# A change to a kernel

A Trainium2 kernel in Tile. Each change is traced through the code before it is run; then its result is given, and at the end why.

## The inputs

From the reference program:

~~~python
D_MODEL = 1024
BATCH = 1
SEQ = 256
DEPTH = 4
N_MIXERS = 3
N_GDN = (DEPTH + 2) // 3
N_SB = (DEPTH + 1) // 3
N_DSA = DEPTH // 3
D_FF = 2816
NORM_EPS = 1e-6
ROPE_THETA = 500000.0
Q_BLOCK = 128
GDN_HEADS = 8
GDN_HEAD_DIM = 128
GDN_DIM = GDN_HEADS * GDN_HEAD_DIM
GDN_CONV = 4
GDN_CHUNK = 64
GDN_IN = 4 * GDN_DIM + 2 * GDN_HEADS
SB_HEADS = 8
SB_HEAD_DIM = 128
SB_DIM = SB_HEADS * SB_HEAD_DIM
DSA_HEADS = 8
DSA_Q_RANK = 384
DSA_KV_RANK = 256
DSA_ROPE_DIM = 32
DSA_NOPE_DIM = 96
DSA_QK_DIM = DSA_ROPE_DIM + DSA_NOPE_DIM
DSA_V_DIM = 128
DSA_IDX_HEADS = 8
DSA_IDX_DIM = 64
DSA_TOPK_MAX = 256
DSA_IN = DSA_Q_RANK + DSA_KV_RANK + DSA_ROPE_DIM + DSA_IDX_DIM + DSA_IDX_HEADS
DEPTH_2 = 2
GRID_W = 64
CTX_LEN = 256
N_SUB = 3
NA_HEADS = 8
NA_HEAD_DIM = 64
NA_KH = 8
NA_KW = 16
ML_HEADS = 4
ML_HEAD_DIM = 128
ML_CHUNK = 128
ROPE_THETA_2 = 10000.0
SG_CHUNK = 128
SG_WIDTH = 2048
SG_GROUPS = 8
NA_WIDTH = NA_HEADS * NA_HEAD_DIM
ML_WIDTH = ML_HEADS * ML_HEAD_DIM
def setup_inputs(seed=0):
    out = dict(first_inputs(seed))
    for name, value in second_inputs(seed + 1).items():
        if name != "x":
            out[name + "_2"] = value
    return out
def setup_inputs(seed=0):
    import zlib
    import numpy as np
    out = dict(_drawn_inputs(seed))
    spreads = {}
    factors = {'dsa_cq_norm': 3.309,
     'dsa_ckv_norm': 8.0,
     'dsa_kidx_norm': 3.391,
     'na_rpb_2': 47.613,
     'ml_head_g_2': 8.0,
     'sg_ln_g_2': 8.0,
     'sg_ln_b_2': 40.959,
     'sg_b_s_2': 3.888}
    for name, (base, spread) in spreads.items():
        noise = np.random.default_rng([zlib.crc32(name.encode()), seed]).standard_normal(out[name].shape)
        drawn = base * np.exp(spread * noise) if base else spread * noise
        out[name] = jnp.asarray(drawn.astype(out[name].dtype))
    for name, factor in factors.items():
        out[name] = (out[name] * factor).astype(out[name].dtype)
    return out
~~~

## The kernel

This version passes the check below. Parts that the changes do not touch are left out, as marked.

~~~python
import math
from contextlib import ExitStack, contextmanager
import numpy as np
import concourse.bacc as bacc
import concourse.bass as bass
import concourse.tile as tile
from concourse import bass_utils, mybir
F32 = mybir.dt.float32
F32R = mybir.dt.float32r
AF = mybir.ActivationFunctionType
ALU = mybir.AluOpType
AX = mybir.AxisListType
PSUM = bass.MemoryType.PSUM
D = 1024
NT = 2
FF = 2816
EPS = 1e-6
NEG = -1e30
def units_of(rows, groups):
    out = []
    for cols in groups:
        width = sum(w for _, w in cols)
        nk = min(2 * (1024 // width), rows // 128)
        out.append([(k0, min(nk, rows // 128 - k0), cols)
                    for k0 in range(0, rows // 128, nk)])
    return out
def weave(main, other, every):
    n = 0
    for _ in main:
        n += 1
        if n % every == 0:
            next(other, None)
    for _ in other:
        pass
def skewed(n, *stages):
    for step in range(n + len(stages) - 1):
        for s in reversed(range(len(stages))):
            if 0 <= step - s < n:
                stages[s](step - s)
def window_bias(rpb):
    rows, width, kw = 4, 64, 16
# ... lines 42 to 50 left out
class Weights:
    def __init__(self, net, name, array, groups):
# ... lines 53 to 58 left out
        for g in self.groups:
            self.first.append(i)
            for k0, nk, cols in g:
                width = sum(w for _, w in cols)
                at = 0
                view = packed[i, :, :nk * width].reshape(128, nk, width)
                for c0, w in cols:
                    view[:, :, at:at + w] = array[k0 * 128:(k0 + nk) * 128, c0:c0 + w].reshape(
                        nk, 128, w).transpose(1, 0, 2)
                    at += w
                i += 1
        self.ap = net.input(name, packed)
class Net:
    def __init__(self, nc, inputs):
        self.nc = nc
        self.inputs = inputs
        self.arrays = {}
        self.n = 0
        self.mods = {}
        self.fresh = False
        self.background = iter(())
    def input(self, name, array):
        array = np.ascontiguousarray(array)
        self.arrays[name] = array
        return self.nc.dram_tensor(name, array.shape, mybir.dt.from_np(array.dtype),
                                   kind="ExternalInput").ap()
    def start(self, tc, ctx):
        self.tc = tc
        nc = self.nc
        pool = lambda name, bufs, **k: ctx.enter_context(tc.tile_pool(name=name, bufs=bufs, **k))
        self.cp = pool("consts", 1)
        self.rawp = pool("raw", 3)
        self.hip = pool("whi", 4)
# ... lines 92 to 94 left out
        self.p1 = pool("slot1", 15)
        self.sp = pool("small", 30)
        self.gp = pool("gates", 2)
        self.mp = pool("modacc", 2)
        self.acc = pool("acc", 4, space=PSUM)
        self.cx = pool("context", 6)
        self.cx.tile([128, D], F32, name="probe", tag="cx")
        self.ps = pool("ps", 4, space=PSUM)
        i = np.arange(128)
        part, free = i[:, None], i[None, :]
        blk = np.arange(32)
        tables = {
            "ident": part == free,
            "ones": np.ones((128, 128)),
            "le": part <= free,
            "lt": part < free,
            "gt": part > free,
            "ge": part >= free,
            "ident32": part % 32 == blk[None, :],
        }
        tables["after"] = (part < free) * NEG
        tables["before"] = (part > free) * NEG
        for b in (1, 2, 4, 8, 16):
            r, c = part % 32 // b, blk[None, :] // b
            tables[f"level{b}"] = (c % 2 == 1) & (r == c - 1)
        width = sum(v.shape[1] for v in tables.values())
        src = self.input("c_tables", np.concatenate([v.astype(np.float32) for v in tables.values()], 1))
        self.tables = self.cp.tile([128, width], F32, name="tables")
        nc.sync.dma_start(self.tables, src)
        at = 0
        for k, v in tables.items():
            setattr(self, k, self.tables[:, at:at + v.shape[1]])
            at += v.shape[1]
        self.mhalf = self.cp.tile([128, 1], F32, name="mhalf")
        nc.vector.memset(self.mhalf, -0.5)
    def t4(self, shape, name="a", dtype=F32):
        return self.p4.tile(shape, dtype, name=self.uid(name), tag="s4")
    def t2(self, shape, name="b", dtype=F32):
        return self.p2.tile(shape, dtype, name=self.uid(name), tag="s2")
    def t1(self, shape, name="c", dtype=F32):
        return self.p1.tile(shape, dtype, name=self.uid(name), tag="s1")
    def ts(self, n, name="s"):
        return self.sp.tile([128, n], F32, name=self.uid(name), tag="sm")
    def bank(self, shape=(128, 512), name="p"):
        return self.ps.tile(list(shape), F32, name=self.uid(name), tag="ps")
    def uid(self, s):
        self.n += 1
        return f"{s}_{self.n}"
    def wload(self, w, g, u0=0, u1=None):
        nc = self.nc
        out = []
        for j, (k0, nk, cols) in list(enumerate(w.groups[g]))[u0:u1]:
            width = sum(c for _, c in cols)
            n = nk * width
            raw = self.rawp.tile([128, 2048], F32, name=self.uid("raw"), tag="raw")
            nc.sync.dma_start(raw[:, :n], w.ap[w.first[g] + j][:, :n])
            step = -(-nk // 2)
            for a in range(0, nk, step):
                kn = min(step, nk - a)
                hi = self.hip.tile([128, kn, width], F32R, name=self.uid("wh"), tag="wh")
                lo = self.lop.tile([128, kn, width], F32R, name=self.uid("wl"), tag="wl")
                part = raw[:, a * width:(a + kn) * width].rearrange("p (k c) -> p k c", k=kn)
                nc.scalar.activation(hi, part, AF.Copy)
                nc.vector.tensor_sub(lo, part, hi)
                out.append((k0 + a, kn, hi, lo))
        return out
    def mm3(self, out, xh, xl, wh, wl, start, stop):
        t = self.nc.tensor
        t.matmul(out, xh, wh, start=start, stop=False)
        t.matmul(out, xh, wl, start=False, stop=False)
        t.matmul(out, xl, wh, start=False, stop=stop)
    def mmk(self, outs, xts, units, c0, c1, first=True, last=True, by_tile=False):
        if by_tile:
            for out, xt in zip(outs, xts):
                self.mmk([out], [xt], units, c0, c1, first, last)
            return
        for j, (k0, nk, hi, lo) in enumerate(units):
            for k in range(nk):
                for out, (xh, xl) in zip(outs, xts):
                    self.mm3(out, xh[:, k0 + k], xl[:, k0 + k], hi[:, k, c0:c1], lo[:, k, c0:c1],
                             first and j == 0 and k == 0,
                             last and j == len(units) - 1 and k == nk - 1)
    def rstd(self, x, n, eps=EPS):
        nc = self.nc
        ss, r = self.ts(1), self.ts(1)
        junk = self.t4([128, x.shape[-1]], "junk")
        nc.scalar.activation(junk, x, AF.Square, accum_out=ss)
        nc.vector.tensor_scalar(ss, ss, 1.0 / n, eps, op0=ALU.mult, op1=ALU.add)
        nc.gpsimd.tensor_tensor(r, ss, self.mhalf, op=ALU.pow)
        return r
    def parts(self, nk, name):
        make = self.t4 if nk > 4 else self.t2
        return make([128, nk, 128], name + "h", F32R), make([128, nk, 128], name + "l", F32R)
    def split(self, hi, lo, src):
        self.nc.scalar.activation(hi, src, AF.Copy)
        self.nc.vector.tensor_sub(lo, src, hi)
    def transposed(self, x, nk, gain=None, shift=None, name="xt", into=None):
        nc = self.nc
        hi, lo = into or self.parts(nk, name)
        for k0 in range(0, nk, 4):
            kn = min(4, nk - k0)
            pt = self.bank((128, 4, 128), "pt")
            for k in range(kn):
                nc.tensor.transpose(pt[:, k], x[:, (k0 + k) * 128:(k0 + k + 1) * 128], self.ident)
            if gain is None:
                self.split(hi[:, k0:k0 + kn], lo[:, k0:k0 + kn], pt[:, :kn])
                continue
            if shift is not None:
                full = self.t2([128, 4, 128], "xg")
            for k in range(kn):
                g = gain[:, k0 + k:k0 + k + 1]
                if shift is None:
                    nc.scalar.activation(hi[:, k0 + k], pt[:, k], AF.Copy, scale=g)
                    nc.vector.scalar_tensor_tensor(lo[:, k0 + k], pt[:, k], g, hi[:, k0 + k],
                                                   op0=ALU.mult, op1=ALU.subtract)
                else:
                    b = shift[:, k0 + k:k0 + k + 1]
                    nc.scalar.activation(hi[:, k0 + k], pt[:, k], AF.Identity, scale=g, bias=b)
                    nc.vector.tensor_scalar(full[:, k], pt[:, k], g, b, op0=ALU.mult, op1=ALU.add)
                    nc.vector.tensor_sub(lo[:, k0 + k], full[:, k], hi[:, k0 + k])
        return hi, lo
    def ffn(self, x, xts, rs, wgu, wdn, residual):
        nc = self.nc
        nch = 6
        acc = self.accs()
        hts = {}
        def chunk(c):
            if c:
                for _ in range(4):
                    next(self.background, None)
            if c < 5:
                ug, uu = self.wload(wgu, 2 * c), self.wload(wgu, 2 * c + 1)
                width, g0, u0 = 512, 0, 0
            else:
                ug = uu = self.wload(wgu, 10)
                width, g0, u0 = 256, 0, 256
            sgs = []
            pgs = [self.bank() for _ in range(NT)]
            self.mmk(pgs, xts, ug, 0, 512, by_tile=c == 0)
            for t in range(NT):
                sg = self.t2([128, width], "sg")
                nc.scalar.activation(sg, pgs[t][:, :width], AF.Silu, scale=1.0 if rs is None else rs[t])
                sgs.append(sg)
            pus = [p[:, width:] for p in pgs]
            if c < 5:
                pus = [self.bank() for _ in range(NT)]
                self.mmk(pus, xts, uu, 0, 512)
            for t in range(NT):
                pu, sg = pus[t], sgs[t]
                h = self.t2([128, width], "h")
                if rs is None:
                    nc.vector.tensor_mul(h, pu, sg)
                else:
                    nc.vector.scalar_tensor_tensor(h, pu, rs[t], sg, op0=ALU.mult, op1=ALU.mult)
                hts[c, t] = self.transposed(h, width // 128, name="ht")
        def down(c, n, units, tiles=range(NT)):
            for j, (_, kn, hi, lo) in enumerate(units):
                for k in range(kn):
                    for t in tiles:
                        hh, hl = hts[c, t]
                        kt = kn * j + k
                        s = slice(512 * n, 512 * n + 512) if c == 5 else slice(0, 512)
                        self.mm3(acc[t][n], hh[:, kt], hl[:, kt], hi[:, k, s], lo[:, k, s],
                                 c == 0 and kt == 0, c == 5 and kt == 1)
        chunk(0)
        for c in range(1, nch):
            chunk(c)
            for n in range(2 if c < 5 else 1):
                down(c - 1, n, self.wload(wdn, 2 * (c - 1) + n))
        u4, u5 = self.wload(wdn, 9), self.wload(wdn, 10)
        out = []
        for t in range(NT):
            down(5, 0, u5, [t])
            down(4, 1, u4, [t])
            down(5, 1, u5, [t])
            out.append(residual(x[t], acc[t], t))
        return out
    def accs(self):
        return [[self.acc.tile([128, 512], F32, name=self.uid("acc"), tag="acc") for _ in range(2)]
                for _ in range(NT)]
    def half(self, x, acc, t):
        xn = self.t4([128, D], "x")
        for n in range(2):
# ... lines 278 to 280 left out
        return xn
    def ffn_weights(self, name, gu, down):
        groups = []
        for c in range(5):
            groups += [[(512 * c, 512)], [(FF + 512 * c, 512)]]
        groups.append([(2560, 256), (FF + 2560, 256)])
        wgu = Weights(self, name + "_gu", gu, groups)
        wdn = DownWeights(self, name + "_dn", down)
        return wgu, wdn
    def cols(self, name, rows):
        a = np.concatenate([r.reshape(-1, 128) for r in rows], 0).T
        ap = self.input(name, a)
        t = self.cp.tile([128, a.shape[1]], F32, name=name)
        self.nc.sync.dma_start(t, ap)
        return t
    def rms_ffn(self, x, gain, wgu, wdn):
        xts = [self.transposed(x[t], 8, gain) for t in range(NT)]
        rs = [self.rstd(x[t], D) for t in range(NT)]
        return self.ffn(x, xts, rs, wgu, wdn, self.half)
    def load_x(self, name, a):
        ap = self.input(name, a)
        out = []
        for t in range(NT):
            xt = self.t4([128, D], "x")
            self.nc.sync.dma_start(xt, ap[t * 128:(t + 1) * 128])
            out.append(xt)
        return out
    def normed(self, x, gain):
        xts = [self.transposed(x[t], 8, gain) for t in range(NT)]
        rs = [self.rstd(x[t], D) for t in range(NT)]
        self.fresh = True
        return rs, xts
    def project(self, w, g, xts, use, tiles=range(NT)):
        units = self.wload(w, g)
        width = sum(c for _, c in w.groups[g][0][2])
        ps = [self.acc.tile([128, width], F32, name=self.uid("pj"), tag="acc") for _ in tiles]
        self.mmk(ps, [xts[t] for t in tiles], units, 0, width, by_tile=self.fresh)
        self.fresh = False
        for t, p in zip(tiles, ps):
            use(t, p)
    def project_out(self, w, xts, x, residual):
        acc = self.accs()
        for n in range(2):
            last = len(w.groups[n])
            for u in range(0, last, 2):
                units = [(k0 % 8, *more) for k0, *more in self.wload(w, n, u, u + 2)]
                parts = [xt[u // 2] if isinstance(xt, list) else xt for xt in xts]
                self.mmk([a[n] for a in acc], parts, units, 0, 512, u == 0, u + 2 == last,
                         by_tile=n == 1 and u + 2 == last)
        return [residual(x[t], acc[t], t) for t in range(NT)]
    def full(self, x, acc, t):
        xn = self.t4([128, D], "x")
        for n in range(2):
# ... lines 334 to 336 left out
    def halves(self, name, array):
        return Weights(self, name, array, [[(c, 512)] for c in range(0, array.shape[1], 512)])
# ... lines 339 to 345 left out
    def stick_breaking(self, x, gain, w_in, w_out):
        nc = self.nc
        rs, xts = self.normed(x, gain)
        qt, kt, v = [None] * 2, [None] * 2, [None] * NT
        for t in range(NT):
            v[t] = self.t4([128, 8, 128], "v")
        def heads(g, scale):
            dst = self.t4([128, 4, 256], "qk")
            def use(t, p):
                nat = self.t2([128, 512], "nat")
                nc.scalar.activation(nat, p, AF.Copy, scale=rs[t])
                pt = self.bank((128, 4, 128), "pt")
                for h in range(4):
                    nc.tensor.transpose(pt[:, h], nat[:, h * 128:(h + 1) * 128], self.ident)
                nc.vector.tensor_scalar(dst[:, :, t * 128:(t + 1) * 128], pt, scale, None, op0=ALU.mult)
            self.project(w_in, g, xts, use)
            return dst
# ... lines 363 to 368 left out
        def breaks(g, h):
            z = self.bank((128, 384), "z")
            nc.tensor.matmul(z[:, :256], kt[g][:, h, :128], qt[g][:, h, :], start=True, stop=True)
            nc.tensor.matmul(z[:, 256:], kt[g][:, h, 128:], qt[g][:, h, 128:], start=True, stop=True)
            la, lb, lf = self.t2([128, 384], "la"), self.t2([128, 384], "lb"), self.t2([128, 384], "lf")
            first = nc.scalar.activation(la, z, AF.Abs)
            with self.table_of_log_and_exp(first):
                nc.scalar.activation(la, la, AF.Exp, scale=-1.0)
                nc.scalar.activation(la, la, AF.Ln, bias=1.0)
            nc.vector.scalar_tensor_tensor(lb, z, 0.0, la, op0=ALU.min, op1=ALU.subtract)
            nc.vector.tensor_sub(lf, lb, z)
            nc.vector.tensor_mul(diag(lf), diag(lf), earlier)
            logs[g, h] = lb, lf
        def weights(g, h):
            lb, lf = logs[g, h]
            s = self.bank((128, 384), "sfx")
            nc.tensor.matmul(s[:, :256], self.gt, lf[:, :256], start=True, stop=False)
            nc.tensor.matmul(s[:, 128:256], self.ones, lf[:, 256:], start=False, stop=True)
            nc.tensor.matmul(s[:, 256:], self.gt, lf[:, 256:], start=True, stop=True)
            nc.vector.tensor_add(lb, s, lb)
            nc.scalar.activation(lb, lb, AF.Exp)
            nc.vector.tensor_mul(diag(lb), diag(lb), earlier)
            att[g, h] = lb
        def attend(g, h):
            o = self.bank((128, 256), "o")
            hs, lb = 4 * g + h, att[g, h]
            nc.tensor.matmul(o, v[0][:, hs, :], lb[:, :256], start=True, stop=False)
            nc.tensor.matmul(o[:, 128:], v[1][:, hs, :], lb[:, 256:], start=False, stop=True)
            for t in range(NT):
                hi, lo = ots[t]
                self.split(hi[:, hs], lo[:, hs], o[:, t * 128:(t + 1) * 128])
        def values(g):
            def use(t, p):
                nc.scalar.activation(v[t][:, 4 * g:4 * g + 4].rearrange("p a b -> p (a b)"), p,
                                     AF.Copy, scale=rs[t])
            self.project(w_in, 4 + g, xts, use)
        for g in range(2):
            qt[g] = heads(g, 128 ** -0.5)
            kt[g] = heads(2 + g, 1.0)
            skewed(4, lambda h: breaks(g, h), lambda h: weights(g, h))
        for g in range(2):
            values(g)
            for h in range(4):
                attend(g, h)
        return self.project_out(w_out, ots, x, self.full)
    def gdn(self, x, gain, j):
        nc, inp = self.nc, self.inputs
        H = 8
        w_in = Weights(self, f"gdn_in{j}", inp["gdn_w_in"][j],
# ... lines 418 to 424 left out
        rs, xts = self.normed(x, gain)
        ba = self.t1([128, NT, 16], "ba")
        def gates(t, p):
            nc.vector.tensor_scalar(ba[:, t], p, rs[t], None, op0=ALU.mult)
# ... lines 429 to 468 left out
        def conv_group(g6, table, g2=None, which=0):
            nat = [self.t2([128, 512], "nat") for _ in range(NT)]
            def use(t, p):
                nc.scalar.activation(nat[t], p, AF.Copy, scale=rs[t])
            self.project(w_in, g6, xts, use)
            ys = []
            for pr in range(2):
                pt = self.bank((128, 2, 256), "pt")
                for c in range(2):
                    for t in range(NT):
                        nc.tensor.transpose(pt[:, c, t * 128:(t + 1) * 128],
                                            nat[t][:, (2 * pr + c) * 128:(2 * pr + c + 1) * 128], self.ident)
                y = self.t2([128, 2, 256], "y")
                for c in range(2):
                    taps = conv[:, 4 * g6 + 2 * pr + c, :]
                    nc.scalar.activation(y[:, c], pt[:, c], AF.Copy, scale=taps[:, 3:4])
                    for s in range(1, 4):
                        nc.vector.scalar_tensor_tensor(y[:, c, s:], pt[:, c, :256 - s], taps[:, 3 - s:4 - s],
                                                       y[:, c, s:], op0=ALU.mult, op1=ALU.add)
                with self.tc.issue_after(table.ins):
                    if g2 is None:
                        nc.scalar.activation(y, y, AF.Silu)
                    else:
                        for t in range(NT):
                            nc.scalar.activation(kq[t][g2][:, 2 * pr:2 * pr + 2, which, :],
                                                 y[:, :, t * 128:(t + 1) * 128], AF.Silu)
                ys.append(y)
            return ys
        nrm = self.t1([128, 2, NT, H], "nrm")
        inv_nk = self.ts(16)
        def squares(g2, which):
            pn = self.bank((128, NT, 4), "pn")
            for t in range(NT):
                sq = self.t2([128, 4, 128], "sq")
                nc.scalar.activation(sq, kq[t][g2][:, :, which, :], AF.Square)
                for c in range(4):
                    nc.tensor.matmul(pn[:, t, c:c + 1], sq[:, c], self.ones[:, :1], start=True, stop=True)
            sc = 128.0 if which else 1.0
            n = nrm[:, which, :, 4 * g2:4 * g2 + 4]
            nc.vector.tensor_scalar(n, pn, sc, sc * EPS, op0=ALU.mult, op1=ALU.add)
            if not which:
                nc.vector.tensor_copy(bt(inv_nk)[:, :, 4 * g2:4 * g2 + 4], n)
            nc.gpsimd.tensor_tensor(n, n, self.mhalf[:, :, None].to_broadcast([128, NT, 4]), op=ALU.pow)
            if not which:
                i = bt(inv_nk)[:, :, 4 * g2:4 * g2 + 4]
                nc.vector.tensor_mul(i, i, n)
# ... lines 515 to 519 left out
        def products(g2):
            g4 = slice(4 * g2, 4 * g2 + 4)
            nk = nrm[:, 0, :, g4]
            nc.vector.tensor_mul(bt(bn)[:, :, g4], bt(beta)[:, :, g4], nk)
            nc.vector.tensor_mul(bt(bnn)[:, :, g4], bt(bn)[:, :, g4], nk)
            for t in range(NT):
                nc.vector.tensor_mul(lt_[t][:, g4], lt_[t][:, g4],
                                     bt(bnn)[:, t, g4, None].to_broadcast([128, 4, 128]))
                nc.vector.tensor_mul(qm[t][:, g4], qm[t][:, g4],
                                     nk[:, t, :, None].to_broadcast([128, 4, 128]))
            for pr in range(2):
                for t in range(NT):
                    kp = kq[t][g2][:, 2 * pr:2 * pr + 2]
                    pk = self.bank((128, 2, 2, 128), "pk")
                    for c in range(2):
                        nc.tensor.matmul(pk[:, c], kp[:, c, 0, :], kp[:, c], start=True, stop=True)
                    hs = slice(4 * g2 + 2 * pr, 4 * g2 + 2 * pr + 2)
                    nc.vector.tensor_mul(lt_[t][:, hs], pk[:, :, 0], lt_[t][:, hs])
                    nc.vector.tensor_mul(qm[t][:, hs], pk[:, :, 1], qm[t][:, hs])
            nc.vector.tensor_mul(ed[:, g4], ed[:, g4], nk[:, 0])
            pt = self.bank((128, 4, 128), "pt")
            for c in range(4):
                nc.tensor.transpose(pt[:, c], kq[0][g2][:, c, 0, :], self.ident)
            nc.vector.tensor_mul(kd[:, g4], pt, ed[:, g4, None].to_broadcast([128, 4, 128]))
        for g2 in range(2):
            conv_group(2 + g2, e_last, g2, 0)
            squares(g2, 0)
            conv_group(g2, e_last, g2, 1)
            squares(g2, 1)
            products(g2)
        vn = [self.t4([128, H, 128], "vn") for _ in range(NT)]
        zs = [self.t4([128, H, 128], "z") for _ in range(NT)]
        def rest():
            for g2 in range(2):
                ys = conv_group(4 + g2, e_last)
                yield
                for t in range(NT):
                    pt = self.bank((128, 4, 128), "pt")
                    for c in range(4):
                        nc.tensor.transpose(pt[:, c], ys[c // 2][:, c % 2, t * 128:(t + 1) * 128], self.ident)
                    nc.vector.tensor_mul(vn[t][:, 4 * g2:4 * g2 + 4], pt, inv_nk[
                        :, 8 * t + 4 * g2:8 * t + 4 * g2 + 4, None].to_broadcast([128, 4, 128]))
                yield
            for g2 in range(2):
                def use(t, p):
                    zt = zs[t][:, 4 * g2:4 * g2 + 4]
                    with self.tc.issue_after(e_last.ins):
                        nc.scalar.activation(flat(zt), p, AF.Silu, scale=rs[t])
                    nc.vector.tensor_mul(zt, zt, norm[:, None, :].to_broadcast([128, 4, 128]))
                self.project(w_in, 6 + g2, xts, use)
                yield
        weave(self.inverses(lt_), rest(), 2)
        wide4 = lambda a: a[:, :, None].to_broadcast([128, 4, 128])
        state = self.t4([128, H, 128], "state")
        inv = us = lt_
        os_ = vn
        key = lambda h, t, which: kq[t][h // 4][:, h % 4, which, :]
        for t in range(NT):
            for n in range(2):
                hs = slice(4 * n, 4 * n + 4)
                rhs = vn[t]
                if t:
                    ks = self.bank((128, 4, 128), "ks")
                    for h in range(4 * n, 4 * n + 4):
                        nc.tensor.matmul(ks[:, h % 4], key(h, t, 0), state[:, h], start=True, stop=True)
                    rhs = self.t2([128, 4, 128], "r")
# ... lines 586 to 627 left out
    def inverses(self, lts):
        nc = self.nc
        H = 8
# ... lines 631 to 633 left out
        def tiles(out, lhs, rhs):
            for h in range(H):
                for q in quads:
                    nc.tensor.matmul(out[q, h], lhs[q, h], rhs[q, h], start=True, stop=True)
        def flipped(u):
            t = small("t32")
            nc.vector.transpose(t.rearrange("p a b -> p (a b)"), u.rearrange("p a b -> p (a b)"))
            return t
# ... lines 642 to 711 left out
    def dsa(self, x, gain):
        nc, inp = self.nc, self.inputs
        H, TOPK = 8, 64
# ... lines 715 to 729 left out
        rs, xts = self.normed(x, gain)
        def rotate(dst, src, t, half, at):
            n = src.shape[1]
            b = lambda a: a[:, None, :].to_broadcast([128, n, half])
# ... lines 734 to 766 left out
        def queries(t, p):
            nc.scalar.activation(cq[t], p, AF.Copy, scale=rs[t])
            rq[t] = self.rstd(cq[t], 384)
            cqts[t] = self.transposed(cq[t], 3, gains[:, 0:3], name="cq")
# ... lines 771 to 814 left out
        def qi_src(qi):
            c = self.t1([128, H, 16], "qis")
            nc.vector.tensor_copy(c, qi[:, :, :16])
            return c
# ... lines 819 to 821 left out
        kt = [self.t4([128, 4, 256], "kt") for _ in range(2)]
# ... lines 823 to 845 left out
            def use(t, p):
                nc.scalar.activation(v[t][:, 4 * g:4 * g + 4].rearrange("p a b -> p (a b)"), p,
                                     AF.Copy, scale=rkv[t])
# ... lines 849 to 874 left out
        def attend(h):
            p = probs[h]
            o = self.bank((128, 256), "o")
            nc.tensor.matmul(o, v[0][:, h], p[:, 0:2].rearrange("p a b -> p (a b)"), start=True, stop=False)
            nc.tensor.matmul(o[:, 128:], v[1][:, h], p[:, 2], start=False, stop=True)
            for t in range(NT):
                hi, lo = ots[t]
                self.split(hi[:, h], lo[:, h], o[:, t * 128:(t + 1) * 128])
        def selections():
            for t in range(NT):
                yield from select(t)
        def heads():
            for make in (head_queries, head_keys, head_values):
                for g in range(2):
                    make(g)
                    yield
        weave(heads(), selections(), 1)
        skewed(H, scores, flips, attend)
        return self.project_out(w_out, ots, x, self.full)
    def first_block(self, x):
        inp = self.inputs
        self.background = self.modulation()
        for i in range(4):
            kind, j = i % 3, i // 3
            gains = self.cols(f"gains{i}", [inp["ffn1_norm"][i], inp["mix_norm"][i], inp["ffn2_norm"][i]])
            before = self.ffn_weights(f"ffn1_{i}", inp["ffn1_w_gu"][i], inp["ffn1_w_down"][i])
            x = self.rms_ffn(x, gains[:, :8], *before)
            gain = gains[:, 8:16]
            if kind == 0:
                x = self.gdn(x, gain, j)
            elif kind == 1:
                x = self.stick_breaking(x, gain, self.halves("sb_in", inp["sb_w_in"][j]),
                                        self.halves("sb_out", inp["sb_w_out"][j]))
            else:
                x = self.dsa(x, gain)
            after = self.ffn_weights(f"ffn2_{i}", inp["ffn2_w_gu"][i], inp["ffn2_w_down"][i])
            x = self.rms_ffn(x, gains[:, 16:], *after)
        return self.final(x, "final_norm")
    def cols_input(self, name, array):
        ap = self.input(name, array)
        t = self.cp.tile(list(array.shape), F32, name=name)
        self.nc.sync.dma_start(t, ap)
        return t
    def modulation(self):
        nc, inp = self.nc, self.inputs
        cond = self.cols_input("cond", np.concatenate(
            [inp["c_2"].reshape(8, 128).T, inp["c_ctx_2"].reshape(8, 128).T], 1))
        nc.scalar.activation(cond, cond, AF.Silu)
        yield
        for l in range(2):
            w = Weights(self, f"w_mod{l}", inp["w_mod_2"][l], [[(c, 512)] for c in range(0, 9216, 512)])
            b = self.cols_input(f"b_mod{l}", np.concatenate(
                [inp["b_mod_2"][l].reshape(72, 128).T, inp["norm_g_2"][l].reshape(24, 128).T], 1))
            terms = {0: 9, 1: 0 if l else 5}
            for m in terms:
                if terms[m]:
                    self.mods[l, m] = self.cp.tile([128, 72], F32, name=f"mod{l}{m}")
            sums = {}
            def finish(m, j, n):
                out = self.mods[l, m][:, 24 * j:24 * j + 8 * n]
                p = self.bank((128, 24))[:, :8 * n]
                for q in range(4):
                    nc.tensor.matmul(p[32 * q:32 * q + 32], self.ident32,
                                     sums[m].rearrange("p (c q) -> p q c", q=4)[:, q, :8 * n],
                                     start=True, stop=True)
                nc.vector.tensor_add(out, p, b[:, 24 * j:24 * j + 8 * n])
                s = out[:, 8:16]
                nc.vector.scalar_tensor_tensor(s, s, 1.0, b[:, 72 + 8 * j:80 + 8 * j],
                                               op0=ALU.add, op1=ALU.mult)
            for term in range(9):
                who = [m for m in terms if term < terms[m]]
                if term % 3 == 0:
                    for m in who:
                        sums[m] = self.mp.tile([128, 96], F32, name=self.uid("msum"), tag="ms", bufs=3)
                for n in range(2):
                    accs = [self.mp.tile([128, 512], F32, name=self.uid("ma"), tag="ma") for _ in who]
                    for u, (k0, nk, _) in enumerate(w.groups[2 * term + n]):
                        for a in range(0, nk, 2):
                            raw = self.gp.tile([128, 2, 512], F32, name=self.uid("mr"), tag="gate")
                            nc.sync.dma_start(raw, w.ap[w.first[2 * term + n] + u][
                                :, a * 512:a * 512 + 1024].rearrange("p (k c) -> p k c", k=2))
                            for m, acc in zip(who, accs):
                                for k in range(2):
                                    c = cond[:, 8 * m + k0 + a + k:8 * m + k0 + a + k + 1]
                                    if k0 + a + k == 0:
                                        nc.vector.tensor_scalar(acc, raw[:, k], c, None, op0=ALU.mult)
                                    else:
                                        nc.vector.scalar_tensor_tensor(acc, raw[:, k], c, acc,
                                                                       op0=ALU.mult, op1=ALU.add)
                            yield
                    for m, acc in zip(who, accs):
                        flip = self.mp.tile([128, 512], F32, name=self.uid("mf"), tag="mf", bufs=1)
                        nc.vector.transpose(flip, acc)
                        at = 16 * (term % 3 * 2 + n)
                        nc.vector.tensor_reduce(sums[m][:, at:at + 16],
                                                flip.rearrange("p (b j) -> p b j", j=32), axis=AX.X, op=ALU.add)
                for m in who:
                    if term % 3 == 2 or term == terms[m] - 1:
                        finish(m, term // 3, term % 3 + 1)
    def gate_rows(self, l, m, j):
        nc = self.nc
        col = self.mods[l, m][:, 24 * j + 16:24 * j + 24]
        out = self.gp.tile([128, D], F32, name=self.uid("gate"), tag="gate")
        for n in range(2):
            d = self.t2([128, 4, 128], "dg")
            nc.vector.tensor_mul(d, self.ident[:, None, :].to_broadcast([128, 4, 128]),
                                 col[:, 4 * n:4 * n + 4, None].to_broadcast([128, 4, 128]))
            p = self.bank()
            nc.tensor.matmul(p, self.ones, d.rearrange("p a b -> p (a b)"), start=True, stop=True)
            nc.scalar.activation(out[:, 512 * n:512 * n + 512], p, AF.Copy, scale=1.0 if j == 1 else 0.5)
        return out
    def modulated(self, x, l, m, j):
        xts = []
        for t in range(NT):
            r = self.rstd(x[t], D)
            xs = self.t4([128, D], "xs")
            self.nc.vector.tensor_scalar(xs, x[t], r, None, op0=ALU.mult)
            mod = self.mods[l, m][:, 24 * j:24 * j + 16]
            xts.append(self.transposed(xs, 8, mod[:, 8:], mod[:, :8]))
        return xts
    def gated(self, l, m, j):
        gate = self.gate_rows(l, m, j)
        def residual(x, acc, t):
            xn = self.t4([128, D], "x")
            for n in range(2):
                s = slice(n * 512, n * 512 + 512)
                self.nc.vector.tensor_mul(xn[:, s], acc[n], gate[:, s])
                self.nc.vector.tensor_add(xn[:, s], xn[:, s], x[:, s])
            return xn
        return residual
    def modulated_ffn(self, x, l, m, j, weights):
        xts = self.modulated(x, l, m, j)
        return self.ffn(x, xts, None, *weights, self.gated(l, m, j))
    def second_block(self, x):
        nc, inp = self.nc, self.inputs
        fw = {(l, i): self.ffn_weights(f"ffn_2_{l}{i}", inp["ffn_w_in_2"][l, i], inp["ffn_w_out_2"][l, i])
              for l in range(2) for i in range(2)}
        for _ in self.background:
            pass
        xc = self.load_x("ctx", inp["ctx_2"][0])
        xc = self.modulated_ffn(xc, 0, 1, 0, fw[0, 0])
        mw = self.even_weights()
        ctx = self.even_context(xc, mw)
        x = self.modulated_ffn(x, 0, 0, 0, fw[0, 0])
        x = self.even_mixer(x, ctx, mw)
        x = self.modulated_ffn(x, 0, 0, 2, fw[0, 1])
        x = self.modulated_ffn(x, 1, 0, 0, fw[1, 0])
        x = self.spatial_gating(x)
        x = self.modulated_ffn(x, 1, 0, 2, fw[1, 1])
        return self.final(x, "final_g_2")
    def final(self, x, name):
        nc = self.nc
        g = self.t4([128, D], "fg")
        nc.sync.dma_start(g, self.input(name + "_rows", np.broadcast_to(self.inputs[name], (128, D))))
        out = []
        for t in range(NT):
            r = self.rstd(x[t], D)
            o = self.t4([128, D], "x")
            nc.vector.scalar_tensor_tensor(o, x[t], r, g, op0=ALU.mult, op1=ALU.mult)
            out.append(o)
        return out
    def spatial_gating(self, x):
        nc, inp = self.nc, self.inputs
# ... lines 1038 to 1042 left out
        xts = self.modulated(x, 1, 0, 1)
# ... lines 1044 to 1053 left out
        def activations(g):
            def use(t, p):
                nc.scalar.activation(uv[t][g // 2][:, 512 * (g % 2):512 * (g % 2) + 512], p, AF.Gelu_apprx_tanh)
            self.project(w_in, g, xts, use)
# ... lines 1058 to 1091 left out
    def even_weights(self):
        inp = self.inputs
        w = Weights(self, "mix_in", inp["mix_w_in_2"][0],
                    [[(c, 512)] for c in range(0, 3584, 512)] + [[(3584, 16)]])
        b = self.cols_input("ml_gate_b", np.broadcast_to(inp["ml_gate_b_2"][0].reshape(16), (128, 16)))
        return w, b
# ... lines 1098 to 1101 left out
        def use(t, p):
            nc.vector.tensor_add(g[:, t], p, b)
# ... lines 1104 to 1115 left out
    def even_context(self, xc, mw):
        nc = self.nc
        w, b = mw
        xts = self.modulated(xc, 0, 1, 1)
        self.fresh = True
        li, lf = self.memory_gates(w, b, xts)
        kx = self.t4([128, 4, 256], "kx")
        vx = self.t4([128, NT, 512], "vx")
        kb = self.t4([128, NT, 4, 128], "kbx")
        vb = [self.t4([128, 4, 129], "vbx") for _ in range(NT)]
        self.project(w, 1, xts, lambda t, p: self.flipped_heads(p, kx, t, 1.0))
        self.project(w, 2, xts, lambda t, p: nc.scalar.activation(vx[:, t], p, AF.Copy))
        self.project(w, 4, xts, lambda t, p: nc.scalar.activation(
            kb[:, t].rearrange("p a b -> p (a b)"), p, AF.Copy, scale=128 ** -0.5))
        def values(t, p):
            nc.vector.memset(vb[t][:, :, 128:], 1.0)
            nc.scalar.activation(vb[t][:, :, :128], p.rearrange("p (a b) -> p a b", a=4), AF.Copy)
        self.project(w, 5, xts, values)
        pw = self.bank((128, NT, 2, 4))
        m = nc.tensor.matmul
        m(pw[:, 0, 0], self.gt, lf[:, 0, 0], start=True, stop=False)
        m(pw[:, 0, 0], self.ones, lf[:, 1, 0], start=False, stop=True)
        m(pw[:, 0, 1], self.lt, lf[:, 0, 1], start=True, stop=True)
        m(pw[:, 1, 0], self.gt, lf[:, 1, 0], start=True, stop=True)
        m(pw[:, 1, 1], self.lt, lf[:, 1, 1], start=True, stop=False)
        m(pw[:, 1, 1], self.ones, lf[:, 0, 1], start=False, stop=True)
        wt = self.t1([128, NT, 8], "wt")
        flat = lambda a: a.rearrange("p t d h -> p t (d h)")
        nc.vector.tensor_add(wt, flat(pw), flat(li))
        pm = self.bank((128, 512))
        m(pm[:8, 256:257], flat(lf)[:, 0], self.ones[:, :1], start=True, stop=False)
        m(pm[:8, 256:257], flat(lf)[:, 1], self.ones[:, :1], start=False, stop=True)
        for t in range(NT):
            nc.tensor.transpose(pm[:8, t * 128:(t + 1) * 128], wt[:, t], self.ident)
        mx = self.ts(1)
        dg = self.ts(8)
        nc.vector.tensor_reduce(mx[:8], pm[:8, :257], axis=AX.X, op=ALU.max)
        nc.vector.tensor_scalar(dg[:8], self.ident[:8, :8], mx[:8], None, op0=ALU.mult)
        pb = self.bank((128, 8))
        m(pb, self.ones[:8, :], dg[:8], start=True, stop=True)
        m0 = self.cp.tile([128, 8], F32, name="m0")
        nc.vector.tensor_copy(m0, pb)
        nc.vector.tensor_sub(wt, wt, m0[:, None, :].to_broadcast([128, NT, 8]))
        with self.table_of_log_and_exp(None):
            nc.scalar.activation(wt, wt, AF.Exp)
        mem = [self.t4([128, 4, 129], "mem") for _ in range(2)]
        for d in range(2):
            ka = self.t4([128, NT, 4, 128], "ka")
            nc.vector.tensor_mul(ka, kb, wt[:, :, 4 * d:4 * d + 4, None].to_broadcast([128, NT, 4, 128]))
            for n in range(2):
                pc = self.bank((128, 2, 129))
                for h in range(2):
                    for t in range(NT):
                        m(pc[:, h], ka[:, t, 2 * n + h], vb[t][:, 2 * n + h], start=t == 0, stop=t == 1)
                nc.scalar.activation(mem[d][:, 2 * n:2 * n + 2], pc, AF.Copy)
        return kx, vx, mem, m0
    def flipped_heads(self, p, dst, t, scale):
        nc = self.nc
        nat = self.t2([128, 512], "nat")
        nc.scalar.activation(nat, p, AF.Copy, scale=scale)
        self.flip4(nat, dst, t)
    def flip4(self, nat, dst, t):
# ... lines 1178 to 1180 left out
        self.nc.vector.tensor_copy(dst[:, :, t * 128:(t + 1) * 128], pt)
    def even_mixer(self, x, ctx, mw):
        nc, inp = self.nc, self.inputs
        (w, b), (kx, vx, mem, m0) = mw, ctx
# ... lines 1185 to 1194 left out
        xts = self.modulated(x, 0, 0, 1)
        so = self.t4([128, NT, 512], "so")
        def out_gate(t, p):
            nc.scalar.activation(so[:, t], p, AF.Sigmoid)
            nc.vector.tensor_mul(so[:, t], so[:, t], head_g)
# ... lines 1200 to 1405 left out
def launch(inputs, program, out_shapes):
    nc = bacc.Bacc("TRN2", target_bir_lowering=False, num_devices=1)
    net = Net(nc, inputs)
    outs = [nc.dram_tensor(f"out_{i}", s, F32, kind="ExternalOutput").ap()
            for i, s in enumerate(out_shapes)]
    with tile.TileContext(nc) as tc, ExitStack() as ctx:
        net.start(tc, ctx)
        program(net, *outs)
    r = bass_utils.run_bass_kernel_spmd(nc, [net.arrays], core_ids=[0])
    return [r.results[0][f"out_{i}"] for i in range(len(out_shapes))]
def kernel(**inputs):
    inputs = {name: np.asarray(a) for name, a in inputs.items()}
    def program(net, out):
# ... lines 1419 to 1424 left out
~~~

## The check

Each version is built for the chip and then run in the instruction-level simulator with its race detector on. The run must end, and the outputs must be finite and agree with the reference within bounds. A version can fail by a data race, a semaphore race, a deadlock, NaN or inf, wrong values, a read of memory that it has not written, or a refusal by the build. The simulator fills memory that was never written with NaN and refuses most reads of bytes that still belong to an earlier tile. Tile gives a tile its slot at its first write; tiles of one tag take their slots in the order in which the code first writes them, while other ready work may be reordered; a deadlock over slots is found when the kernel is built.

## Change 1, to the kernel above

~~~diff
--- before.py
+++ after.py
@@ -15,6 +15,7 @@
 NT = 2
 FF = 2816
 EPS = 1e-6
+FILL = (1, 0, 1, 2, 4)
 NEG = -1e30
 def units_of(rows, groups):
     out = []
@@ -76,7 +77,7 @@
         self.n = 0
         self.mods = {}
         self.fresh = False
-        self.background = iter(())
+        self.background = self.filler = iter(())
     def input(self, name, array):
         array = np.ascontiguousarray(array)
         self.arrays[name] = array
@@ -98,7 +99,6 @@
         self.mp = pool("modacc", 2)
         self.acc = pool("acc", 4, space=PSUM)
         self.cx = pool("context", 6)
-        self.cx.tile([128, D], F32, name="probe", tag="cx")
         self.ps = pool("ps", 4, space=PSUM)
         i = np.arange(128)
         part, free = i[:, None], i[None, :]
@@ -220,7 +220,7 @@
         hts = {}
         def chunk(c):
             if c:
-                for _ in range(4):
+                for _ in range(5):
                     next(self.background, None)
             if c < 5:
                 ug, uu = self.wload(wgu, 2 * c), self.wload(wgu, 2 * c + 1)
@@ -405,6 +405,7 @@
         for g in range(2):
             qt[g] = heads(g, 128 ** -0.5)
             kt[g] = heads(2 + g, 1.0)
+            self.fill(FILL[3])
             skewed(4, lambda h: breaks(g, h), lambda h: weights(g, h))
         for g in range(2):
             values(g)
@@ -546,6 +547,7 @@
             squares(g2, 0)
             conv_group(g2, e_last, g2, 1)
             squares(g2, 1)
+            self.fill(FILL[0])
             products(g2)
         vn = [self.t4([128, H, 128], "vn") for _ in range(NT)]
         zs = [self.t4([128, H, 128], "z") for _ in range(NT)]
@@ -569,6 +571,7 @@
                 self.project(w_in, 6 + g2, xts, use)
                 yield
         weave(self.inverses(lt_), rest(), 2)
+        self.fill(FILL[1])
         wide4 = lambda a: a[:, :, None].to_broadcast([128, 4, 128])
         state = self.t4([128, H, 128], "state")
         inv = us = lt_
@@ -576,6 +579,7 @@
         key = lambda h, t, which: kq[t][h // 4][:, h % 4, which, :]
         for t in range(NT):
             for n in range(2):
+                self.fill(FILL[2])
                 hs = slice(4 * n, 4 * n + 4)
                 rhs = vn[t]
                 if t:
@@ -889,11 +893,12 @@
                     make(g)
                     yield
         weave(heads(), selections(), 1)
+        self.fill(FILL[4])
         skewed(H, scores, flips, attend)
         return self.project_out(w_out, ots, x, self.full)
     def first_block(self, x):
         inp = self.inputs
-        self.background = self.modulation()
+        self.prepare()
         for i in range(4):
             kind, j = i % 3, i // 3
             gains = self.cols(f"gains{i}", [inp["ffn1_norm"][i], inp["mix_norm"][i], inp["ffn2_norm"][i]])
@@ -983,14 +988,76 @@
             nc.tensor.matmul(p, self.ones, d.rearrange("p a b -> p (a b)"), start=True, stop=True)
             nc.scalar.activation(out[:, 512 * n:512 * n + 512], p, AF.Copy, scale=1.0 if j == 1 else 0.5)
         return out
-    def modulated(self, x, l, m, j):
+    def fill(self, n=1):
+        for _ in range(n):
+            next(self.filler, None)
+    def context_ffn(self, wgu, wdn):
+        nc = self.nc
+        src = self.input("ctx", self.inputs["ctx_2"][0])
+        def load(t):
+            x = self.t4([128, D], "cx")
+            nc.sync.dma_start(x, src[t * 128:(t + 1) * 128])
+            return x
+        part = lambda shape, dtype: self.cx.tile(shape, dtype, name=self.uid("cx"), tag="cx")
+        xts = [(part([128, 8, 128], F32R), part([128, 8, 128], F32R)) for _ in range(NT)]
+        self.modulated([load(t) for t in range(NT)], 0, 1, 0, xts)
+        out = [part([128, D], F32) for _ in range(NT)]
+        yield
+        def product(g):
+            ps = [self.acc.tile([128, 512], F32, name=self.uid("cp"), tag="acc") for _ in range(NT)]
+            self.mmk(ps, xts, self.wload(wgu, g), 0, 512)
+            return ps
+        for c in range(6):
+            width = 512 if c < 5 else 256
+            sgs = [self.mp.tile([128, width], F32, name=self.uid("cs"), tag="ma") for _ in range(NT)]
+            ps = product(2 * c)
+            for t in range(NT):
+                nc.scalar.activation(sgs[t], ps[t][:, :width], AF.Silu)
+            ps = [p[:, width:] for p in ps]
+            if c < 5:
+                yield
+                ps = product(2 * c + 1)
+            hts = []
+            for t in range(NT):
+                nc.vector.tensor_mul(sgs[t], ps[t], sgs[t])
+                ht = self.gp.tile([128, 2, width // 128, 128], F32R, name=self.uid("ch"), tag="gate")
+                hts.append(self.transposed(sgs[t], width // 128, into=(ht[:, 0], ht[:, 1])))
+            yield
+            units = None
+            for n in range(2):
+                if units is None or c < 5:
+                    units = self.wload(wdn, 2 * c + n)
+                ps = [self.acc.tile([128, 512], F32, name=self.uid("cd"), tag="acc") for _ in range(NT)]
+                s = slice(512 * n, 512 * n + 512)
+                for j, (_, kn, hi, lo) in enumerate(units):
+                    for k in range(kn):
+                        for t in range(NT):
+                            hh, hl = hts[t]
+                            kt = kn * j + k
+                            w = s if c == 5 else slice(0, 512)
+                            self.mm3(ps[t], hh[:, kt], hl[:, kt], hi[:, k, w], lo[:, k, w],
+                                     kt == 0, kt == width // 128 - 1)
+                for t in range(NT):
+                    if c == 0:
+                        nc.scalar.activation(out[t][:, s], ps[t], AF.Copy)
+                    else:
+                        nc.vector.tensor_add(out[t][:, s], ps[t], out[t][:, s])
+                if c < 5:
+                    yield
+        gate = self.gate_rows(0, 1, 0)
+        for t in range(NT):
+            x = load(t)
+            nc.vector.tensor_mul(out[t], out[t], gate)
+            nc.vector.tensor_add(out[t], out[t], x)
+        self.context = out
+    def modulated(self, x, l, m, j, into=(None, None)):
         xts = []
         for t in range(NT):
             r = self.rstd(x[t], D)
             xs = self.t4([128, D], "xs")
             self.nc.vector.tensor_scalar(xs, x[t], r, None, op0=ALU.mult)
             mod = self.mods[l, m][:, 24 * j:24 * j + 16]
-            xts.append(self.transposed(xs, 8, mod[:, 8:], mod[:, :8]))
+            xts.append(self.transposed(xs, 8, mod[:, 8:], mod[:, :8], into=into[t]))
         return xts
     def gated(self, l, m, j):
         gate = self.gate_rows(l, m, j)
@@ -1005,14 +1072,19 @@
     def modulated_ffn(self, x, l, m, j, weights):
         xts = self.modulated(x, l, m, j)
         return self.ffn(x, xts, None, *weights, self.gated(l, m, j))
+    def prepare(self):
+        inp = self.inputs
+        self.fw = {(l, i): self.ffn_weights(f"ffn_2_{l}{i}", inp["ffn_w_in_2"][l, i], inp["ffn_w_out_2"][l, i])
+                   for l in range(2) for i in range(2)}
+        self.background = self.modulation()
+        self.filler = self.context_ffn(*self.fw[0, 0])
     def second_block(self, x):
         nc, inp = self.nc, self.inputs
-        fw = {(l, i): self.ffn_weights(f"ffn_2_{l}{i}", inp["ffn_w_in_2"][l, i], inp["ffn_w_out_2"][l, i])
-              for l in range(2) for i in range(2)}
-        for _ in self.background:
-            pass
-        xc = self.load_x("ctx", inp["ctx_2"][0])
-        xc = self.modulated_ffn(xc, 0, 1, 0, fw[0, 0])
+        fw = self.fw
+        for rest in (self.background, self.filler):
+            for _ in rest:
+                pass
+        xc = self.context
         mw = self.even_weights()
         ctx = self.even_context(xc, mw)
         x = self.modulated_ffn(x, 0, 0, 0, fw[0, 0])
~~~

### Trace

1. The diff, in order.
- `FILL = (1, 0, 1, 2, 4)`: filler step counts.
- `self.filler`: an empty generator at first.
- `probe` removed: it named tag `cx` (6 slots of 4 KiB); the new code names that tag itself.
- `ffn`: 5 background steps per chunk, formerly 4.
- `fill(...)` calls in `stick_breaking`, `gdn` (three places) and `dsa`.
- `prepare` replaces the direct `modulation()` and builds `fw` earlier.
- `context_ffn`: uses tags `s4`, `cx`, `acc`, `ma`, `gate`, `ps`, `raw`, `wh`, `wl`.
- `modulated(..., into)` passes destinations to `transposed`.
- `second_block` drains both generators and takes `self.context`.

2. Does `cx` have enough slots? `xts` has two pairs of [128, 8, 128] F32R tiles, four tiles of 4096 bytes per partition. `out` adds two [128, 1024] F32 tiles of 4096 bytes. That is six tiles for six slots, each as large as the removed probe, so no later tile has to wait for one.

3. Are the new operands legal? `into=(ht[:, 0], ht[:, 1])` is F32R in SBUF, and `ht` holds 2·512·4 = 4096 bytes, the size of the other `gate` tiles. `split` writes it on the Scalar and Vector engines from PSUM, with one PSUM input for the subtraction. `tensor_mul(sgs[t], ps[t], sgs[t])` has one PSUM input as well, in line with the Trainium skill's PSUM page, which allows a Vector instruction at most one tensor input there. Default `into=(None, None)` falls through `into or self.parts(...)`.

4. Shapes at c = 5: `product(10)` gives [128, 512]; `p[:, :256]` feeds Silu and `p[:, 256:]` the product. `units` loads `wdn` group 10 once, for n = 0, and is kept for n = 1. Stop is at `kt == 1`, the last of two. Each `ps` group starts and stops in its own tile. These agree with `ffn`.

5. How far is modulation when the filler first needs it? For `w_mod`, width is 512, so `units_of` gives nk = min(4, 8) = 4 and two units. With `a` in 0, 2 that is 4 yields per `n`, 8 per term. Call 1 of the generator ends at the yield after the Silu of `cond`. Calls 2 to 25 end at the 24 yields of terms 0 to 2. The first `ffn` makes 5 steps in chunks 1 to 5, so 25 calls. The generator then stands at the last yield of term 2, n = 1, before `nc.vector.transpose(flip, acc)` and before `finish(m, 0, 3)`.

6. Who writes `mods[0, 1]` before its first read? `fill(FILL[0])` at g2 = 0 in layer 0 runs `self.modulated(..., 0, 1, 0, xts)`, which reads `mod[:, 8:]` and `mod[:, :8]` of `self.mods[0, 1]`. The dictionary entry exists since call 2, so Python does not stop. Its only writers in the printed lines, `nc.vector.tensor_add(out, p, ...)` and the `scalar_tensor_tensor` on `s` after it in `finish`, first come in call 26, during the second `ffn`. The read therefore precedes the write in code order by one step. Nothing orders the value into the read; this is a read of unwritten memory if a run gets that far.

7. Filler calls in layer 0's `gdn`: `FILL[0]` twice, `FILL[1]` none, `FILL[2]` four times, six in all.
- Call 1: modulated inputs.
- Call 2: c = 0 gate product and `sgs`.
- Call 3: up product, `hts`.
- Calls 4 and 5: down for n = 0 and n = 1.
- Call 6: c = 1, new `sgs` written by Silu, then yield.
Call 7 comes only in layer 1's `stick_breaking`, after two more `ffn` runs.

8. What does call 2 meet in tag `ma`? The pool has 2 slots. Two modulation `accs` of term 2, n = 1 hold both, since their `flip` is written in call 26. The c = 0 `sgs` must wait for those flips. Those flips need only `mf` and already loaded data, no further `gate` tile, and may be scheduled ahead of code order. So this wait by itself can end.

9. What about call 6? The c = 1 `sgs` are two tiles and take both `ma` slots. Their last readers are `tensor_mul(sgs[t], ps[t], sgs[t])` and the transposes and split of call 7. Between them lie background calls 26 to 75. Call 26 finishes term 2 and goes on to term 3, whose `accs` are two new `ma` tiles, first written after the c = 1 `sgs`. They wait until call 7's readers are done.

10. Can call 7 run early? Its transposes write PSUM banks and `split` writes `ht`, tag `gate`, 2 slots. In code order the `gate` tiles before it include every `raw` of calls 26 to 75. The first two `raw` tiles of term 3 can be loaded, and then both slots are full. They are released only after `tensor_scalar(acc, raw[:, k], ...)` has run into `accs`, which have no slot. The third `raw` waits, and `ht` comes behind it in the tag's order.

11. Does the cycle have a way out? Could `sgs` be released before `ht` is written? Its transposes go into one `pt` bank of four blocks each, and tile 0's could run without `ht`. Transposes for tile 0 and tile 1 take two `ps` banks, so correction to step 10: `sgs` itself is read only by the multiplication and the transposes, not by `split`. Release thus needs two `ps` banks in call 7's place, not `ht` directly.

12. Are those banks reachable? Tag `ps` has 4 slots, in code order. Before call 7 stand the banks of `finish`: `p` in call 26 for term 2 is reachable, but `finish(m, 1, ...)` at terms 4 and 5 also allocates `ps` banks within calls 26 to 75. Those first writes need `sums[m]` of terms 3 and 4, which need the stalled `accs`. Call 7's `pt` must follow them in the tag's order, as must the later banks of the main `ffn`. The cycle closes: `accs` of term 3 → c = 1 `sgs` → call 7's `pt` → `finish` bank → `sums` of term 3 → `accs`.

13. Other places: `self.context` is set before use by the drain loop in `second_block`, and `background` is drained before `filler`. The omitted parts of `start` and `inverses` do not bear on the cycle.

14. Two faults stand. The early read of `mods[0, 1]` would show only in execution as far as the stated rules go, though the builder's treatment of a slotless read is not shown. The slot cycle over `ma` and `ps` holds on every schedule and is met at build. The forecast is a deadlock, with the unwritten read as the next likely result.

Verdict before the run: it deadlocks (chance of passing: 3 in 100).

### Result

The version deadlocked.

~~~text
DeadlockException: Deadlock detected!
Tile mr_796_4566 (needed by I-4567, InstDMACopy from kernel.py::959) is waiting for a slot of tag 'gate' of pool 'gates' (bufs=2); all of that tag's slots are held by mr_794_4554, mr_795_4560.
Tile ma_792_4552 (needed by I-4556, InstTensorScalarPtr from kernel.py::965) is waiting for a slot of tag 'ma' of pool 'modacc' (bufs=2); all of that tag's slots are held by cs_677_3996, cs_678_3997.
Tile wh_973_5428 (needed by I-5430, InstActivation from kernel.py::157) is waiting for a slot of tag 'wh' of pool 'whi' (bufs=4); all of that tag's slots are held by wh_963_5408, wh_965_5412, wh_968_5418, wh_970_5422.
Tile raw_1001_5606 (needed by I-5607, InstDMACopy from kernel.py::150) is waiting for a slot of tag 'raw' of pool 'raw' (bufs=3); all of that tag's slots are held by raw_972_5426, raw_977_5436, raw_996_5572.
If the tiles on a line above must be live at the same time, raise bufs= for their tag or give some of them another tag.
  line 1495, in kernel: return launch(inputs, program, [(1, NT * 128, D)])[0]
  line 1483, in launch: with tile.TileContext(nc) as tc, ExitStack() as ctx:
~~~

## Trying a fix

Steps 9 and 10 found it: `ma_792` of term 3 waits on `cs_677`, `cs_678`, and `mr_796` behind `mr_794`, `mr_795`. Needed: whole filler chunks between background runs, and no half-done modulation term at a fill, which likewise cures step 6's early read of `mods[0, 1]`.

~~~diff
--- before.py
+++ after.py
@@ -79,4 +79,5 @@
         self.fresh = False
         self.background = self.filler = iter(())
+        self.midway = False
     def input(self, name, array):
         array = np.ascontiguousarray(array)
@@ -548,5 +549,6 @@
             conv_group(g2, e_last, g2, 1)
             squares(g2, 1)
-            self.fill(FILL[0])
+            if g2 == 0:
+                self.fill(FILL[0])
             products(g2)
         vn = [self.t4([128, H, 128], "vn") for _ in range(NT)]
@@ -948,4 +950,5 @@
                                                op0=ALU.add, op1=ALU.mult)
             for term in range(9):
+                self.midway = True
                 who = [m for m in terms if term < terms[m]]
                 if term % 3 == 0:
@@ -977,4 +980,6 @@
                     if term % 3 == 2 or term == terms[m] - 1:
                         finish(m, term // 3, term % 3 + 1)
+                self.midway = False
+                yield
     def gate_rows(self, l, m, j):
         nc = self.nc
@@ -990,4 +995,6 @@
         return out
     def fill(self, n=1):
+        while self.midway:
+            next(self.background, None)
         for _ in range(n):
             next(self.filler, None)
~~~

Filler calls end at 5, 9 and 13 after the first three mixers, so `cs` and `ch` tiles never span a background run. The last mixer ends at 18, holding `cs`, but modulation's 163 yields are spent within seven `ffn` runs of 25. Each fill first completes the open term, `finish` included. The new risk is slot pressure on `ps`, `s2` or `gate` where the shifted steps land, and left-out lines could hold more than is visible. Chance of passing: 77 in 100.

The patched version passed the check.

The run confirms that both slots and values come out right; the patched version was not run on a chip. The patch cures the fault. It gives up one filler step in each `gdn`: 18 calls are made in the first block, where the change made 20, and the rest fall to `second_block`. The closing loop and the dropped step were not tested apart, and the fit of calls to chunks still rests on hand-kept counts in `FILL`.

## Why change 1 failed

The stated first-write order of a tag decides the case: tiles that fill all slots of a tag over a generator's `yield` block every later tile of that tag until their last readers have run, and those readers are emitted only when that generator is advanced again. Before the change nothing shared these tags at the wrong time. In the printed lines only `modulation` used `ma`, and `gate_rows` took its `gate` tile only after the loop in `second_block` had drained the background.

On a chip. The build stops while the instructions are being ordered, so no program exists and nothing reaches a chip.

The trace in hindsight. Steps 7, 9 and 12 decided it: call 6 leaves the `sgs` open, calls 26 to 75 lie between, and the bank order closes the ring. The `gate` and `ma` lines of the message bear out steps 9 and 10. The message lists no `ps` tile, so that link of step 12 rests on the code.

Step 9 is false in one point: it counts `split` among the readers of `sgs`, but `split` reads the `pt` bank. Step 11 puts this right, though it names step 10. Step 1's list of tags leaves out `s2` and `sm`, which `transposed`, `gate_rows` and `rstd` use. The trace also did not foresee the `wh` and `raw` lines of the message. Their name numbers lie at most about 210 above `ma_792`, which places these tiles in the second `ffn`, well before call 7: the main `ffn` had stalled as well. None of this changes the ring.

The result settles step 8's doubt: the `cs` tiles did get their slots, so the earlier accumulators were released. The trace looked at modulation's open accumulators only there, where no further `raw` was needed. After 75 calls modulation stands two yields into a group of four, with its accumulator still open when `stick_breaking` calls the filler. The loop on `self.midway` closes that case too.

Step 6's early read of `mods[0, 1]` was not reached by the failing build. The patched version lacks it: after the 25 calls of the first `ffn`, `self.midway` is still true. Each term now has nine yields, so call 25 ends at the sixth of term 2, and the first `fill` advances modulation three times more. The third of these calls, call 28, emits `finish` for term 2 before the filler starts.

To carry over. When two generators share a pool tag and are advanced from different places, list the tiles each holds at every `yield` where it can be left, and check that, where their last readers come after the other generator's next tiles of that tag, enough slots stay free for those tiles.
